# A change to a kernel

A Trainium2 kernel in raw Bass. Each change is traced through the code before it is run; then its result is given, and at the end why.

## The inputs

From the reference program:

~~~python
D_MODEL = 1024
BATCH = 1
SEQ = 1024
DEPTH = 1
DEC_BATCH = 8
DEC_SEQ = 4
PAST_LEN = 2048
PAGE_SIZE = 128
A_HEADS = 8
A_HD = 64
A_W = A_HEADS * A_HD
A_LORA_W = 64
A_LORA_A = 64
A_LORA_G = 128
LNX_EPS = 64e-5
L2_EPS = 1e-24
B_GROUPS = 4
B_GW = 128
B_W = B_GROUPS * B_GW
POOL_WINDOWS = (2, 4, 8, 16)
POOL_BUF = 15
C_HEADS = 8
C_HD = 64
C_W = C_HEADS * C_HD
C_KV = 2
C_HPG = C_HEADS // C_KV
C_KVW = C_KV * C_HD
CMP_BLOCK = 64
N_SEL = 16
WINDOW = 512
Q_BLOCK = 128
FORCE_SCORE = 1e4
NEG = -1e30
N_BUCKETS = 32
MAX_DIST = 128
N_MEM = 256
M_HEADS = 4
M_HD = 128
M_W = M_HEADS * M_HD
D_FF = 4 * D_MODEL
RMS_EPS = 1e-6
OFF_R = 0
OFF_WL = OFF_R + A_W
OFF_K = OFF_WL + A_LORA_W
OFF_V = OFF_K + A_W
OFF_AL = OFF_V + A_W
OFF_GL = OFF_AL + A_LORA_A
A_COLS = OFF_GL + A_LORA_G
OFF_POOL = A_COLS
OFF_Q = OFF_POOL + B_W
OFF_KV = OFF_Q + C_W
OFF_CG = OFF_KV + 6 * C_KVW
OFF_MG = OFF_CG + 3 * C_HEADS
N_IN = OFF_MG + 3 * D_MODEL
~~~

The reference program's inputs, by name, type and shape:

~~~text
x_prompt: float32 [1, 1024, 1024]
x_sample: float32 [8, 4, 1024]
state_rwkv: float32 [1, 8, 8, 64, 64]
state_shift: float32 [1, 8, 1792]
state_pool: float32 [1, 8, 15, 512]
cache_cmp_k: float32 [1, 160, 128, 2, 64]
cache_cmp_v: float32 [1, 160, 128, 2, 64]
cache_slc_k: float32 [1, 160, 128, 2, 64]
cache_slc_v: float32 [1, 160, 128, 2, 64]
cache_win_k: float32 [1, 8, 512, 2, 64]
cache_win_v: float32 [1, 8, 512, 2, 64]
cache_mem_k: float32 [1, 8, 256, 4, 128]
cache_mem_v: float32 [1, 8, 256, 4, 128]
page_table: int32 [8, 16]
mem_prompt: float32 [1, 256, 1024]
rel_bias: float32 [32, 8]
norm_mix_g: float32 [1, 1024]
w_in: float32 [1, 1024, 6680]
shift_mu: float32 [1, 1792]
rwkv_w0: float32 [1, 512]
rwkv_w2: float32 [1, 64, 512]
rwkv_a0: float32 [1, 512]
rwkv_a2: float32 [1, 64, 512]
rwkv_g2: float32 [1, 128, 512]
rwkv_kk: float32 [1, 512]
rwkv_ka: float32 [1, 512]
rwkv_rk: float32 [1, 8, 64]
rwkv_lnx_g: float32 [1, 512]
rwkv_lnx_b: float32 [1, 512]
pool_w: float32 [1, 4, 128, 128]
pool_scale: float32 [1, 512]
nsa_q_g: float32 [1, 64]
nsa_k_g: float32 [1, 3, 64]
w_br_a: float32 [1, 512, 1024]
w_br_b: float32 [1, 512, 1024]
w_br_c: float32 [1, 512, 1024]
w_out: float32 [1, 1024, 1024]
norm_memx_g: float32 [1, 1024]
norm_mem_g: float32 [1, 1024]
w_mq: float32 [1, 1024, 512]
w_mk: float32 [1, 1024, 512]
w_mv: float32 [1, 1024, 512]
mem_q_g: float32 [1, 128]
mem_k_g: float32 [1, 128]
w_mo: float32 [1, 512, 1024]
norm_ffn_g: float32 [1, 1024]
w_ff1: float32 [1, 1024, 4096]
w_ff2: float32 [1, 4096, 1024]
~~~

## The kernel

This version passes the check below. Parts that the changes do not touch are left out, as marked.

~~~python
from contextlib import ExitStack
import numpy as np
import concourse.bass as bass
from concourse import mybir
class Shared:
    pass
F32 = mybir.dt.float32
I32 = mybir.dt.int32
F32R = mybir.dt.float32r
ALU = mybir.AluOpType
ACT = mybir.ActivationFunctionType
AX = mybir.AxisListType
P = 128
D = 1024
KD = D // P
TP = 1024
DB, DT = 8, 4
TS = DB * DT
T = TP + TS
NC3 = 3
NW = T // NC3
TAIL = 15 + TS
T0 = T - TAIL
NTI = TP // P
# ... lines 25 to 30 left out
KVG = 768 + 24
# ... lines 32 to 144 left out
        sb = lambda name, shape: ctx.enter_context(nc.sbuf_tensor(name, shape, F32))
        xin, prow = nc.alloc_sbuf_tensor_at("xin", [P, 3, D], F32, offset=ahead.at), sb("prow", [NPAR, P])
        srow = nc.alloc_sbuf_tensor_at("srow", [DB, A_COLS], F32, offset=K.slab_at)
        sq, rstd = sb("fx_squares", [P, 2, KD, NW]), sb("fx_rstd", [P, 2, NW])
        block = ctx.enter_context(nc.Block())
# ... lines 150 to 206 left out
        def _(e):
            kept = K.x_dram.rearrange("p (k n) -> p k n", k=KD)
            for i in range(NTI + 1):
                e.wait_ge(s_xa, i + 1)
                e.wait_ge(s_xv, i + 1)
                e.dma_start(kept[:, :, P * i:P * i + ntok(i)], K.xT[:, :, P * i:P * i + ntok(i)]).then_inc(s_kept, 16)
            e.wait_ge(s_kept, 16 * (NTI + 1))
# ... lines 214 to 459 left out
    def _(e):
        for dst, src in moves:
            e.dma_start(dst, src).then_inc(s_moved, 16)
        e.wait_ge(s_moved, 16 * len(moves))
def stage_rms(nc, K, name, src, hi, lo, gain, ntok, moves=()):
# ... lines 465 to 467 left out
    with ctx:
        sq = ctx.enter_context(nc.sbuf_tensor(name + "_sq", [P, 2, KD, w], F32))
        rstd = ctx.enter_context(nc.sbuf_tensor(name + "_rstd", [P, 2, w], F32))
        block = ctx.enter_context(nc.Block())
# ... lines 472 to 490 left out
        def _(e):
            for c in range(nchunk):
                e.wait_ge(s_sq, c + 1)
                if c >= 2:
                    e.wait_ge(s_var, c - 1)
                for k in range(KD):
                    mm = e.matmul(K.ps[:, c % 2, 0:w], K.c("ones"), sq[:, c % 2, k, :], start=k == 0, stop=k == KD - 1)
                mm.then_inc(s_sum, 1)
# ... lines 499 to 518 left out
        def _(e):
            for m in range(nblk):
                e.activation(hi[:, m, :], src[:, m, :], ACT.Copy).then_inc(s_hi, 1)
        @block.vector
        def _(e):
            for m in range(nblk):
                e.wait_ge(s_hi, m + 1)
                e.tensor_tensor(lo[:, m, :], src[:, m, :], hi[:, m, :].bitcast(F32), ALU.subtract)
NRAW = 3
# ... lines 528 to 530 left out
    R.nraw, R.at = nraw, nc.sbuf_base
# ... lines 532 to 534 left out
def weight_slots(nc, K, ctx, tag, kb, nraw=NRAW, ahead=None):
# ... lines 536 to 546 left out
    at = 0
# ... lines 548 to 578 left out
        block = ctx.enter_context(nc.Block())
# ... lines 580 to 586 left out
        def _(e):
            for m in range(W.pre, count):
                load_block(e, W, m, [K.d["w_in"][0, :, c0:c0 + w] for c0, w in BLOCKS[first + m]])
            if shifted:
                e.dma_start(K.keep[:, :], K.d["keep"].partition_broadcast(P)).then_inc(s_keep, 16)
                e.wait_ge(s_keep, 16)
        @block.tensor
        def _(e):
            for m in range(count):
                e.wait_ge(W.s_lo, m + 1)
                if m >= 2:
                    e.wait_ge(s_raw, m - 1)
                product(e, K, W, m, xh, xl, 3 * (m % 2), range(KD)).then_inc(W.s_mm, 1)
# ... lines 600 to 649 left out
def stage_rwkv_prep(nc, K, xs, ld):
    KK, A, L = K.oA, K.oB, K.oC
    ctx = ExitStack()
    with ctx:
        w2 = ctx.enter_context(nc.sbuf_tensor("rw_w2a2", [P, 512], F32))
        sq = ctx.enter_context(nc.sbuf_tensor("rw_sq", [P, 2, T], F32))
        rt = ctx.enter_context(nc.sbuf_tensor("rw_root", [32 * NC3, NW], F32))
# ... lines 657 to 661 left out
        block = ctx.enter_context(nc.Block())
# ... lines 663 to 763 left out
        sb = lambda nm, sh: ctx.enter_context(nc.sbuf_tensor("sc" + tag + nm, sh, F32))
# ... lines 765 to 785 left out
        block = ctx.enter_context(nc.Block())
        sem = lambda nm: K.sem(f"sc{tag}_{nm}")
# ... lines 788 to 796 left out
        ps = K.ps
# ... lines 798 to 803 left out
        def part(b, at, w=32):
# ... lines 805 to 1097 left out
def stage_rwkv_prompt(nc, K, xs, ld, S0):
# ... lines 1099 to 1102 left out
    with ctx:
        sb = lambda nm, sh: ctx.enter_context(nc.sbuf_tensor("rs_" + nm, sh, F32))
# ... lines 1105 to 1113 left out
        block = ctx.enter_context(nc.Block())
        sem = lambda nm: K.sem("rs_" + nm)
# ... lines 1116 to 1122 left out
        ps = K.ps
# ... lines 1124 to 1128 left out
        def _(e):
            ident = K.c("ident")
            def turn_operands(c):
# ... lines 1132 to 1135 left out
                cs = slice(n * (c % 2), n * (c % 2) + n)
# ... lines 1137 to 1141 left out
            def scores(c, src, s_out):
                cs = slice(n * (c % 2), n * (c % 2) + n)
# ... lines 1144 to 1147 left out
            def turn_values(c):
                e.wait_ge(s_bt, c + 1)
                cs = slice(n * (c % 2), n * (c % 2) + n)
# ... lines 1151 to 1178 left out
            def rhs(c):
# ... lines 1180 to 1184 left out
                cs = slice(n * (c % 2), n * (c % 2) + n)
# ... lines 1186 to 1204 left out
            def outputs(c):
                cs = slice(n * (c % 2), n * (c % 2) + n)
# ... lines 1207 to 1420 left out
def stage_rwkv_states(nc, K, tag, S0, src, outs):
    nb = DB if tag == "S" else 1
    ctx = ExitStack()
    nm = f"st{tag}{'i' if src is not None else 'o'}"
    with ctx:
        rows = ctx.enter_context(nc.sbuf_tensor(nm + "rows", [64, nb, 8, 64], F32))
        low = ctx.enter_context(nc.sbuf_tensor(nm + "low", [64, nb, 8, 64], F32)) if outs is not None else None
        block = ctx.enter_context(nc.Block())
        s_in, s_t, s_c = K.sem(nm + "_in"), K.sem(nm + "_turned"), K.sem(nm + "_copied")
        s_low, s_out = K.sem(nm + "_lowered"), K.out_sem(nm + "_stored")
# ... lines 1431 to 1433 left out
            def _(e):
                e.dma_start(rows[:, :, :, :], src.rearrange("b h i j -> i b h j")).then_inc(s_in, 16)
            @block.tensor
            def _(e):
                e.wait_ge(s_in, 16)
                for b in range(nb):
                    if b >= 2:
                        e.wait_ge(s_c, b - 1)
                    for h in range(8):
                        mm = e.transpose(K.ps[0:64, b % 2, 64 * h:64 * h + 64], rows[:, b, h, :], K.c("ident")[0:64, 0:64])
                    mm.then_inc(s_t, 1)
            @block.vector
            def _(e):
                for b in range(nb):
                    e.wait_ge(s_t, b + 1)
                    for z in range(2):
                        e.tensor_copy(st4[64 * z:64 * z + 64, :, b, :],
                                      K.ps[0:64, b % 2, :].rearrange("p (c z d) -> p c z d", z=2, d=64)[:, :, z, :])
                    e.drain().then_inc(s_c, 1)
        else:
            @block.tensor
            def _(e):
                e.wait_ge(s_low, 1)
                for b in range(nb):
                    if b >= 2:
                        e.wait_ge(s_c, b - 1)
                    for h in range(8):
                        mm = e.transpose(K.ps[0:64, b % 2, 64 * h:64 * h + 64], low[:, b, h, :], K.c("ident")[0:64, 0:64])
                    mm.then_inc(s_t, 1)
            @block.vector
            def _(e):
                for z in range(2):
                    for b in range(nb):
                        e.tensor_copy(low[:, b, z::2, :], st4[64 * z:64 * z + 64, :, b, :])
                e.drain().then_inc(s_low, 1)
                for b in range(nb):
                    e.wait_ge(s_t, b + 1)
                    e.tensor_copy(rows[:, b, :, :], K.ps[0:64, b % 2, :].rearrange("p (h d) -> p h d", h=8)).then_inc(s_c, 1)
            @block.sync
            def _(e):
                e.wait_ge(s_c, nb)
                e.dma_start(outs.rearrange("b h i j -> i b h j"), rows[:, :, :, :]).then_inc(s_out, 16)
                e.wait_ge(s_out, 16)
def stage_rwkv_out(nc, K, xs, xs_at, moves, kv_raw):
    Y = K.oA
    ctx = ExitStack()
    with ctx:
# ... lines 1481 to 1483 left out
        sq = ctx.enter_context(nc.sbuf_tensor("ro_sq", [P, 2, T], F32))
        rkk = ctx.enter_context(nc.sbuf_tensor("ro_rk", [P, 2, T], F32))
        rt = ctx.enter_context(nc.sbuf_tensor("ro_root", [32 * NC3, NW], F32))
        block = ctx.enter_context(nc.Block())
# ... lines 1488 to 1494 left out
        def _(e):
            e.dma_start(g2[:, :], K.d["rwkv_g2"][0]).then_inc(s_w, 16)
            load_spread(e, K, spread, "H", s_w)
            for q in range(2):
                load_kv_piece(e, K, kv_raw, q, K.out_sem(f"kv_w_in{q}"))
        @block.scalar
        def _(e):
            e.activation(xs[:, B_G, :], xs[:, B_G, :], ACT.Sigmoid).then_inc(s_sg, 1)
            for c in range(4):
                e.wait_ge(s_cen, c + 1)
                if c >= 2:
                    e.wait_ge(s_var, c - 1)
                e.activation(sq[:, c % 2, :], Y[:, c, :], ACT.Square).then_inc(s_sq, 1)
            e.wait_ge(s_ve, 1)
            e.activation(rt[:, :], rt[:, :], ACT.Sqrt).then_inc(s_rt, 1)
        @block.tensor
        def _(e):
            hs = K.c("headsum")
            def over(z, lhs, rhs):
                for n in range(NC3):
                    mm = e.matmul(K.ps[:, 3 * z + n, 0:NW], lhs, rhs[:, NW * n:NW * n + NW], start=True, stop=True)
                return mm
# ... lines 1517 to 1576 left out
        def _(e):
            for dst, src in moves:
                e.dma_start(dst, src).then_inc(s_moved, 16)
            e.wait_ge(s_moved, 16 * len(moves))
def head_map(K, heads):
    at = CCOL["tochan" + heads][0]
# ... lines 1583 to 1589 left out
        mm = e.matmul(K.ps[32 * n:32 * n + 32, bank, 0:NW], pick, sq[:, NW * n:NW * n + NW],
                      start=c == 0, stop=c == 3)
# ... lines 1592 to 1594 left out
        mm = e.matmul(K.ps[:, bank + n, 0:NW], spread[32 * n:32 * n + 8, P * c:P * c + P], rt[32 * n:32 * n + 8, :],
                      start=True, stop=True)
    return mm
def stage_head_rms(nc, K, name, q, heads, width, gain, scale, moves):
    ctx = ExitStack()
    with ctx:
        sq = ctx.enter_context(nc.sbuf_tensor(name + "_sq", [P, 2, T], F32))
        rt = ctx.enter_context(nc.sbuf_tensor(name + "_root", [32 * NC3, NW], F32))
        spread = ctx.enter_context(nc.sbuf_tensor(name + "_to_channels", [32 * NC3, 4 * P], F32))
        block = ctx.enter_context(nc.Block())
# ... lines 1605 to 1607 left out
        def _(e):
            load_spread(e, K, spread, heads, s_map)
# ... lines 1610 to 1613 left out
        def _(e):
            for c in range(4):
                if c >= 2:
                    e.wait_ge(s_sum, c - 1)
                e.activation(sq[:, c % 2, :], q[:, c, :], ACT.Square).then_inc(s_sq, 1)
            e.wait_ge(s_me, 1)
            e.activation(rt[:, :], rt[:, :], ACT.Sqrt).then_inc(s_rt, 1)
# ... lines 1621 to 1654 left out
        block = ctx.enter_context(nc.Block())
# ... lines 1656 to 1715 left out
        def _(e):
            for q in range(8):
                e.wait_ge(s_hi, q + 1)
                k = 2 * (q % 4)
                e.tensor_tensor(wl[q // 4][:, k:k + 2, :], raw[:, q % 2, :, :], wh[q // 4][:, k:k + 2, :].bitcast(F32), ALU.subtract).then_inc(s_lo, 1)
            e.wait_ge(s_pg, 16 * DB)
            e.tensor_scalar(idx[:, :], pages[:, :], 8.0, K.c("eighth"), ALU.mult, ALU.add)
def stage_projections(nc, K, qT, EP, ES, kvt, xh, xl, ahead):
    ctx = ExitStack()
    with ctx:
        sb = lambda nm, sh: ctx.enter_context(nc.sbuf_tensor("pp_" + nm, sh, F32))
# ... lines 1727 to 1732 left out
        block = ctx.enter_context(nc.Block())
        sem = lambda nm: K.sem("pp_" + nm)
# ... lines 1735 to 1739 left out
        K.kv_stores = 6 + 4 + 2
# ... lines 1741 to 1759 left out
        def _(e):
            e.wait_ge(s_k, 1)
            for z in (4, 5):
                for b in range(DB):
                    e.dma_start(K.d["s_" + names[z]][0, b, 512 - DT:512].rearrange("t g d -> t (g d)"),
                                kvt[DT * b:DT * b + DT, NTI, P * z:P * z + P]).then_inc(s_rows, 16)
# ... lines 1766 to 1846 left out
        def _(e):
# ... lines 1848 to 1898 left out
            differences(2)
            low_block(e, W, 5)
# ... lines 1901 to 1912 stand in the diff
            "turned", "copied", "new_turned", "means", "squared", "summed", "mean_sq", "rooted"))
        s_nr, s_l, s_nt, s_vc, s_vr = (K.sem("nk_" + x) for x in ("near_shifted", "keys_low", "near_turned", "vc_copied", "vc_spread"))
# ... lines 1915 to 1918 left out
        s_tt, s_tc, s_tout, s_prow = K.sem("tail_turned"), K.sem("tail_copied"), K.out_sem("tail_stored"), K.out_sem("pool_rows_stored")
        pieces = [(b, at, c0, w) for b in range(NSHIFT) for at, (c0, w) in zip((0, 64), BLOCKS[b])]
        K.tail_stores = 2 * len(pieces) + 1
# ... lines 1922 to 1924 left out
        def _(e):
            load_spread(e, K, spread, "H", s_map)
            e.wait_ge(s_tc, 1)
            for b, at, c0, w in pieces:
                e.dma_start(K.d["p_state_shift"][0, :, c0:c0 + w], tail[14:15, b, at:at + w]).then_inc(s_tout, 16)
            for b, at, c0, w in pieces:
                e.dma_start(K.d["s_state_shift"][0, :, c0:c0 + w], tail[15 + DT - 1:TAIL:DT, b, at:at + w]).then_inc(s_tout, 16)
        @block.tensor
        def _(e):
# ... lines 1934 to 1964 left out
            e.matmul(K.ps[:, 5, 0:P], K.c("rep16")[0:16, :], vc[:, :], start=True, stop=True).then_inc(s_vr, 1)
# ... lines 1966 to 1984 left out
        def _(e):
            e.wait_ge(s_tc, 1)
            e.dma_start(K.d["p_state_pool"][0, 0].rearrange("t (b n) -> t b n", n=P), tail[0:15, B_POOL:B_Q, :]).then_inc(s_prow, 16)
# ... lines 1988 to 1994 stand in the diff
                e.tensor_copy(K.oB[:, g, 0:TP], EP[:, g, 15:])
                e.tensor_copy(K.oB[:, g, TP:T].rearrange("p (b t) -> p b t", t=DT), ES[:, g, :, 15:])
        @block.scalar
        def _(e):
            def keys(z):
                e.wait_ge(s_t, z + 1)
                cs = slice(512 * (z % 2), 512 * (z % 2) + 512)
                for g in range(2):
                    src = K.ps[64 * g:64 * g + 64, z, :]
                    e.activation(kh[0:64, z // 2, g, cs], src, ACT.Copy)
# ... lines 2005 to 2009 left out
            for c in range(4):
                if c >= 2:
                    e.wait_ge(s_qm, c - 1)
                e.activation(qsq[:, c % 2, :], qT[:, c, :], ACT.Square).then_inc(s_qs, 1)
# ... lines 2014 to 2016 left out
            e.activation(rt[:, :], rt[:, :], ACT.Sqrt).then_inc(s_r, 1)
# ... lines 2018 to 2025 left out
        def _(e):
# ... lines 2027 to 2057 left out
            e.tensor_copy(kwn[:, :], K.ps[:, 6, TS:2 * TS]).then_inc(s_nc, 1)
            for z in range(4):
                e.wait_ge(s_c, z + 1)
                cs = slice(512 * (z % 2), 512 * (z % 2) + 512)
                for g in range(2):
                    src, hi = K.ps[64 * g:64 * g + 64, z, :], kh[64 * g:64 * g + 64, z // 2, g, cs].bitcast(F32)
                    mm = e.tensor_tensor(kl[0:64, z // 2, g, cs], src, hi, ALU.subtract)
                mm.then_inc(s_l, 1)
            for c in range(4):
                e.wait_ge(s_qp, c + 1)
# ... lines 2068 to 2074 stand in the diff
    NPT = 4
    def tiles(i):
        return [("s", j) for j in range(i + 1)] + [("w", j) for j in range(max(0, i - 4), i + 1)]
    def shade(i, kind, j):
        return "near" if j >= i - 1 else "edge" if kind == "w" and j == i - 4 else ""
# ... lines 2080 to 2101 left out
    NG = len(spot)
    def plan(u):
        n = len(tiles(units[u][0]))
        at = {"shift": n - 2 if n >= 4 else n - 1, "turn": min(2, n - 1), "final": min(4, n - 1)}
        look = [[] for _ in range(n)]
        if u + 1 < NU:
            L = looks(u + 1)
            m = len(L) - (L[-1][0] == "cmpT")
# ... lines 2110 to 2113 left out
        return at, look
    ctx = ExitStack()
    with ctx:
# ... lines 2117 to 2134 stand in the diff
            ident = K.c("ident")
            done = {"turn": 0, "shift": 0}
# ... lines 2137 to 2169 left out
            def scores(G):
# ... lines 2171 to 2176 left out
                if G >= 2:
# ... lines 2178 to 2180 left out
                    else:
                        e.wait_ge(s_exp, G - 1)
                o = K.ps[:, G % 2, :]
                e.matmul(o, kh[:, z, g, P * j:P * j + P], QA[:, i % 2, 4 * g:4 * g + 4, :].rearrange("p h n -> p (h n)"), start=True, stop=False)
                e.matmul(o, kl[:, z, g, P * j:P * j + P], QB[:, u % 2, :], start=False, stop=True).then_inc(s_sc, 1)
            def values(G):
                u, k = spot[G]
                i, g = units[u]
                kind, j = tiles(i)[k]
                z = KINDS.index(kind)
                first = j == (0 if z == 0 else max(0, i - 4))
# ... lines 2192 to 2198 stand in the diff
                    e.wait_ge(s_fe, u)
                e.wait_ge(s_qb, done["shift"])
# ... lines 2201 to 2205 left out
            def final(u):
                i, g = units[u]
                e.wait_ge(s_scaled, u + 1)
                for b in range(2):
                    o = K.ps[:, 6, P * b:P * b + P]
                    for z in range(2):
                        e.matmul(o, O[:, z, 2 * b:2 * b + 2, :].rearrange("p a d -> p (a d)"), ident, start=z == 0, stop=False)
                    mm = e.matmul(o, vbd[:, P * (2 * g + b):P * (2 * g + b) + P], cT[:, i % 2, :], start=False, stop=True)
                mm.then_inc(s_fin, 1)
# ... lines 2215 to 2220 stand in the diff
                    G = gbase[u] + k
                    scores(G)
                    for c in when[k]:
                        look(u + 1, c)
                    if k == at["shift"] and u + 1 < NU:
                        shift(u + 1)
                    if G >= 2:
                        values(G - 2)
                    if k == at["turn"] and u >= 1:
                        turn(u - 1)
                    if k == at["final"] and u >= 1:
                        final(u - 1)
            values(NG - 2)
            values(NG - 1)
            turn(NU - 1)
            final(NU - 1)
        @block.vector
        def _(e):
            def queries_low(i):
                e.wait_ge(s_qh, 2 * i + 2)
                for pp in (0, 64):
                    src, at = qT[pp:pp + 64, :, P * i:P * i + P], QA[pp:pp + 64, i % 2, pp // 64::2, :]
                    mm = e.tensor_tensor(QA[64 - pp:128 - pp, i % 2, pp // 64::2, :], src, at.bitcast(F32), ALU.subtract)
                mm.then_inc(s_ql, 1)
            def see(u, c):
# ... lines 2246 to 2253 left out
                if form == "cmp":
# ... lines 2255 to 2259 left out
                    e.tensor_tensor(sc[:, :, :], sc[:, :, :], cm[:, :].unsqueeze(2).to_broadcast([P, 8, 16]), ALU.subtract).then_inc(s_ca, 1)
# ... lines 2261 to 2292 left out
            def negmax(u):
# ... lines 2294 to 2296 left out
                e.tensor_reduce(nm[:, u % 2, :, :], mx[:, u % 2, :, :, :], AX.X, ALU.max, negate=True).then_inc(s_nm, 1)
            def biased(G):
# ... lines 2299 to 2305 left out
                if G >= NPT:
                    e.wait_ge(s_val, G - NPT + 1)
# ... lines 2308 to 2310 left out
            def scale(u):
# ... lines 2312 to 2314 left out
                e.reciprocal(co[:, :, :], got[:, :, :, 64])
                e.drain()
                e.tensor_tensor(co[:, :, :], co[:, :, :], kvt[:, i, 776:KVG].rearrange("p (z h) -> p z h", z=2)[:, :, 4 * g:4 * g + 4], ALU.mult)
                e.drain()
                if u >= 1:
# ... lines 2320 to 2325 stand in the diff
            queries_low(0)
            e.drain()
            L = looks(0)
            for c in range(len(L)):
                if L[c][0] == "cmpT":
                    negmax(0)
# ... lines 2332 to 2351 left out
        def _(e):
            def queries_high(i, pp):
                if i >= 2:
                    e.wait_ge(s_sc, gbase[2 * i - 2])
                e.activation(QA[pp:pp + 64, i % 2, pp // 64::2, :], qT[pp:pp + 64, :, P * i:P * i + P], ACT.Copy).then_inc(s_qh, 1)
# ... lines 2357 to 2367 left out
            def exps(G):
                u, k = spot[G]
                i, g = units[u]
# ... lines 2371 to 2381 stand in the diff
                i, g = units[u]
                kind, j = tiles(i)[k]
# ... lines 2384 to 2386 left out
                e.wait_ge(s_val, G + 1)
# ... lines 2388 to 2390 left out
            def cmp_exps(i):
                e.wait_ge(s_ca, i + 1)
                e.activation(sc[:, :, :], sc[:, :, :], ACT.Exp).then_inc(s_ce, 1)
# ... lines 2394 to 2397 left out
                             ACT.Copy).then_inc(s_fe, 1)
            queries_high(0, 0)
# ... lines 2400 to 2405 stand in the diff
                i, g = units[u]
                at, when = plan(u)
                n = len(when)
                for k in range(n):
# ... lines 2410 to 2415 left out
                    if u + 1 < NU:
                        for z in range(2):
                            if k == min(2 + z, at["shift"]):
                                queries_again(u + 1, 64 * z)
                    if k == at["shift"] and u + 1 < NU:
                        shift(u + 1)
                    if G >= 2:
                        evacuate(G - 2)
                    if k == at["final"] and u >= 1:
                        final_out(u - 1)
            evacuate(NG - 2)
            evacuate(NG - 1)
            final_out(NU - 1)
        @block.sync
        def _(e):
            e.wait_ge(K.out_sem("kv_stored"), 16 * K.kv_stores)
# ... lines 2432 to 2437 stand in the diff
    with nc.sbuf_tensor("sr_gates", [TS, 24], F32) as gates, nc.Block() as block:
        s_hz = K.sem("sr_gates_by_head")
        s_g, s_b, s_r = K.sem("sr_rows_stored"), K.sem("sr_biases_in"), K.sem("sr_rows_in")
        @block.sync
        def _(e):
            v = K.bvec.tensor
            for t in range(DT):
                r = slice(t, P, DT)
                e.dma_start(bias[r, 0:SS], bass.AP(tensor=v, offset=REV - PAST - t, ap=[[0, 4], [BVL, 8], [1, SS]])).then_inc(s_b, 16)
                e.dma_start(bias[r, SS:SS + SWN], bass.AP(tensor=v, offset=REV - 512 - t, ap=[[0, 4], [BVL, 8], [1, SWN]])).then_inc(s_b, 16)
        @block.scalar
        def _(e):
            e.dma_start(K.gscr[:, 0:768], kvt[0:TS, NTI, 0:768]).then_inc(s_g, 16)
# ... lines 2451 to 2454 left out
            for q in range(2):
                for t in range(DT):
                    e.dma_start(grow[t:P:DT, q, :], bass.AP(tensor=g, offset=KVG * (16 * q + t) + 768, ap=[[DT * KVG, 4], [3, 8], [1, 3]])).then_inc(s_r, 16)
            for z, c0 in enumerate((384, 640)):
                e.dma_start(vnew[0:DT, :, z, :], bass.AP(tensor=g, offset=c0, ap=[[KVG, DT], [DT * KVG, DB], [1, P]])).then_inc(s_r, 16)
# ... lines 2460 to 2476 left out
def stage_sample_scores(nc, K, Qbd, bias, S, vcb, ksn, kwn, idx, KT, wk):
    ctx = ExitStack()
    with ctx:
        sb = lambda nm, sh: ctx.enter_context(nc.sbuf_tensor("ss_" + nm, sh, F32))
        ck, cv, sk = (sb(x, [P, 2, SLOTS * P]) for x in ("ck", "cv", "sk"))
        kc, sq, rt = sb("kc", [P, SCM]), sb("sq", [P, SCM]), sb("rt", [P, SCM])
        block = ctx.enter_context(nc.Block())
# ... lines 2484 to 2502 left out
        def _(e):
            for b in range(DB):
                if b >= 2:
                    e.wait_ge(s_t, NTG * (b - 1))
                e.dma_start(wk[:, b % 2, :, :], K.d["cache_win_k"][0, b].rearrange("(i p) g d -> p i (g d)", p=P)).then_inc(s_wk[b % 2], 16)
# ... lines 2508 to 2615 left out
def stage_sample_softmax(nc, K, S, coef, grow, moves):
    ctx = ExitStack()
    with ctx:
        sb = lambda nm, sh: ctx.enter_context(nc.sbuf_tensor("sx_" + nm, sh, F32))
        nm, sm, rc = sb("negmax", [P, 2, 3]), sb("sums", [P, 2, 3]), sb("rec", [P, 2, 3])
        pc, sc, s1, s2 = sb("pc", [P, SCM]), sb("score", [P, 33]), sb("left", [P, 33]), sb("left2", [P, 33])
        m1, m2 = sb("top", [P, 8]), sb("top2", [P, 8])
        block = ctx.enter_context(nc.Block())
# ... lines 2624 to 2627 left out
        def _(e):
            for dst, src in moves:
                e.dma_start(dst.bitcast(F32), src.bitcast(F32)).then_inc(K.out_sem("xn_again"), 16)
# ... lines 2631 to 2668 left out
        def _(e):
            for q in range(2):
                for n, z in enumerate((2, 1, 0)):
                    lo, hi = RNG[z]
                    e.wait_ge(s_mx, 3 * q + n + 1)
                    e.activation(S[:, q, lo:hi], S[:, q, lo:hi], ACT.Exp, bias=nm[:, q, z:z + 1], accum_out=sm[:, q, z:z + 1])
                    e.drain().then_inc(s_ex, 1)
        @block.tensor
        def _(e):
            for q in range(2):
                e.wait_ge(s_pc, q + 1)
                e.matmul(K.ps[:, q, 0:SCM], K.c("heads4"), pc[:, :], start=True, stop=True).then_inc(s_sc, 1)
def stage_sample_values(nc, K, S, coef, vcb, vnew, idx, spare):
    ctx = ExitStack()
    NB4 = 20
    with ctx:
        sb = lambda nm, sh: ctx.enter_context(nc.sbuf_tensor("sv_" + nm, sh, F32))
        sv = sb("v", [P, 3, SLOTS * P])
        low = lambda nm, sh, at: nc.alloc_sbuf_tensor_at("sv_" + nm, sh, F32, offset=spare + 4 * at)
        PT, wv = low("PT", [P, NB4, P], 0), low("wv", [P, 2, 4, P], NB4 * P)
        PN = low("PN", [SCM, 3, P], (NB4 + 8) * P)
        o1, o2 = low("o1", [P, P], (NB4 + 11) * P), low("o2", [P, 64], (NB4 + 12) * P)
        block = ctx.enter_context(nc.Block())
# ... lines 2692 to 2695 left out
        def _(e):
            for b in range(DB):
                if b >= 3:
                    e.wait_ge(s_used, b - 2)
                gather(e, sv[:, b % 3, :], K.d["cache_slc_v"], idx, b).then_inc(s_pgs[b % 3], 16)
        @block.sync
        def _(e):
            for b in range(DB):
                if b >= 2:
                    e.wait_ge(s_used, b - 1)
                e.dma_start(wv[:, b % 2, :, :], K.d["cache_win_v"][0, b].rearrange("(i p) g d -> p i (g d)", p=P)).then_inc(s_wv[b % 2], 16)
# ... lines 2707 to 2783 left out
        block = ctx.enter_context(nc.Block())
# ... lines 2785 to 2788 left out
        def _(e):
            for u in range(NU):
                m, br = u // 3, u % 3
                c0 = OFF_MG + D * br + P * m
                load_block(e, W, u, [K.d["w_in"][0, :, c0:c0 + P]])
                if u >= 2:
                    e.wait_ge(s_b, u - 1)
                e.dma_start(wb[:, u % 2, :, :], K.d[names[br]][0, :, P * m:P * m + P].rearrange("(k p) n -> p k n", p=P)).then_inc(s_bin[u % 2], 16)
# ... lines 2797 to 2844 left out
        block = ctx.enter_context(nc.Block())
# ... lines 2846 to 2849 left out
        def _(e):
            for m in range(nblk):
                load_block(e, W, m, [w(m)])
        @block.tensor
        def _(e):
            for m in range(nblk):
                e.wait_ge(W.s_lo, m + 1)
                if m >= 2:
                    e.wait_ge(s_out, m - 1)
                product(e, K, W, m, rh, rl, 3 * (m % 2), range(kb)).then_inc(W.s_mm, 1)
        @block.scalar
        def _(e):
            for m in range(nblk):
                high_block(e, W, m, m // NRAW + 1)
# ... lines 2864 to 2875 left out
def stage_merged_query(nc, K, w, wq, h, hh, hl, x, q, h_at, free_at):
    slot_bytes = 2 * KD * P * 4
    raw = nc.alloc_sbuf_tensor_at("mw_raw", [P, NRAW, KD, P], F32, offset=free_at)
    near = nc.alloc_sbuf_tensor_at("mw_slots", [P, 6, 2, KD, P], F32R, offset=free_at + NRAW * KD * P * 4)
    over = nc.alloc_sbuf_tensor_at("mw_slots_over_h", [P, 2, 2, KD, P], F32R, offset=h_at)
    sq = nc.alloc_sbuf_tensor_at("mw_squares", [P, KD, NW], F32, offset=h_at + 2 * slot_bytes + 512)
# ... lines 2882 to 2895 left out
        def _(e):
            for j in range(NB):
                if j >= NRAW:
                    e.wait_ge(s_wl, j - NRAW + 1)
                src = w(j) if j < KD else wq(j - KD)
                e.dma_start(raw[:, j % NRAW, :, :], src.rearrange("(k p) n -> p k n", p=P)).then_inc(s_in[j % NRAW], 16)
        @block.gpsimd
        def _(e):
            kept = K.x_dram.rearrange("p (k n) -> p k n", k=KD)
            for c in range(NC3):
                if c:
                    e.wait_ge(s_wl, 3 * c)
                e.dma_start(x[:, :, chunk(c)], kept[:, :, chunk(c)]).then_inc(s_x[c], 16)
# ... lines 2909 to 3059 left out
def stage_ffn(nc, K, xh, xl, x):
    GB = 4
    NG = 4 * D // P // GB
# ... lines 3063 to 3078 left out
        block = ctx.enter_context(nc.Block())
# ... lines 3080 to 3160 left out
def stage_mem_prompt(nc, K, q, mkT, mv, o):
    SC = P ** -0.5
    ctx = ExitStack()
    with ctx:
        sb = lambda nm, sh: ctx.enter_context(nc.sbuf_tensor("mp_" + nm, sh, F32))
        Pr = sb("probs", [P, 2, 4, 256])
        nm, sm = sb("negmax", [P, 2, 4]), sb("sums", [P, 2, 4])
        PT = sb("probsT", [P, 8, P])
        block = ctx.enter_context(nc.Block())
# ... lines 3170 to 3202 left out
        def _(e):
            def maxes(i):
# ... lines 3205 to 3233 left out
def stage_mem_sample(nc, K, q, o):
    SC = P ** -0.5
    ctx = ExitStack()
    with ctx:
        sb = lambda nm, sh: ctx.enter_context(nc.sbuf_tensor("ms_" + nm, sh, F32))
# ... lines 3239 to 3241 left out
        Pr, PT = sb("probs", [P, 256]), sb("probsT", [P, 2, P])
        nm, sm = sb("negmax", [P, 1]), sb("sums", [P, 1])
        o1 = sb("o1", [P, P])
        block = ctx.enter_context(nc.Block())
# ... lines 3246 to 3250 left out
        def _(e):
            for b in range(DB):
                if b >= 2:
                    e.wait_ge(s_t, b - 1)
                e.dma_start(kb[:, b % 2, :, :], K.d["cache_mem_k"][0, b].rearrange("(i p) h d -> p i (h d)", p=P)).then_inc(s_k[b % 2], 16)
                if b == 1:
                    for z in range(DB):
                        e.dma_start(vb[:, z, :, :], K.d["cache_mem_v"][0, z].rearrange("(i p) h d -> p i (h d)", p=P)).then_inc(s_v, 16)
# ... lines 3259 to 3337 left out
        block = ctx.enter_context(nc.Block())
# ... lines 3339 to 3341 left out
        def _(e):
            for i in range(NTI + 1):
                n = P if i < NTI else TS
                if i >= 2:
                    e.wait_ge(s_a, i - 1)
                    e.wait_ge(s_v, i - 1)
                for k in range(KD):
                    mm = e.transpose(K.ps[0:n, 2 * (i % 2) + k // 4, P * (k % 4):P * (k % 4) + P], x[:, k, P * i:P * i + n], K.c("ident"))
                mm.then_inc(s_t, 1)
        @block.scalar
        def _(e):
            for i in range(NTI + 1):
                n = P if i < NTI else TS
                e.wait_ge(s_t, i + 1)
                if i >= 3:
                    e.wait_ge(s_out[i % 3], 16 * (i // 3))
                e.activation(rows[0:n, i % 3, 0:512], K.ps[0:n, 2 * (i % 2), :], ACT.Copy).then_inc(s_a, 1)
        @block.vector
        def _(e):
            for i in range(NTI + 1):
                n = P if i < NTI else TS
                e.wait_ge(s_t, i + 1)
                if i >= 3:
                    e.wait_ge(s_out[i % 3], 16 * (i // 3))
                e.tensor_copy(rows[0:n, i % 3, 512:1024], K.ps[0:n, 2 * (i % 2) + 1, :]).then_inc(s_v, 1)
# ... lines 3367 to 3380 left out
        def _(e):
            e.memset(tile[:, :, :], 0.0)
def build(nc, aps):
    with ExitStack() as ctx:
        K = Shared()
        K.d = aps
        K.turn = {}
        K.n_prow = sum(2 if n in ("nsa_q_g", "kg_cmp") else 15 if n == "shift_mu" else 1 for n, _ in PARAMS)
        K.live = []
        def sem(name):
            K.live.append(nc.alloc_semaphore(name))
            return K.live[-1]
# ... lines 3393 to 3396 left out
        K.sem = sem
        stores = {n: nc.alloc_semaphore(n) for n in ("tail_stored", "kv_stored", "stPo_stored", "stSo_stored", "stSi_stored", "xn_again", "kv_w_in0", "kv_w_in1", "kv_rows_stored", "pool_rows_stored",
                                                      "mk_stored", "so_stored0", "so_stored1", "so_stored2")}
        K.out_sem = lambda name: stores[name]
        K.sems = lambda name, n: [K.sem(f"{name}{i}") for i in range(n)]
        K.c = lambda name: K.cst[:, CCOL[name][0]:CCOL[name][0] + CCOL[name][1]]
        K.p = lambda name, k: K.par[:, PCOL[name] + k:PCOL[name] + k + 1]
        sb = lambda name, shape: ctx.enter_context(nc.sbuf_tensor(name, shape, F32))
# ... lines 3405 to 3410 stand in the diff
        sb("slab", [P, 16, T])
        def on_slab(name, at, blocks, dtype=F32):
            return nc.alloc_sbuf_tensor_at(name, [P, blocks, T], dtype, offset=slab + at * T * 4)
        K.slab_at = slab
        K.oA, K.oB, K.oC = (on_slab(n, 4 * z, 4) for z, n in enumerate(("oA", "oB", "oC")))
        K.x_dram = nc.dram_tensor("x_channel_major", (P, KD * T), F32).ap()
        K.xh_dram = nc.dram_tensor("xn_high", (P, KD * T), F32R).ap()
        K.xl_dram = nc.dram_tensor("xn_low", (P, KD * T), F32R).ap()
        K.mkT_dram = nc.dram_tensor("mem_keys_turned", (P, 4 * 256), F32).ap()
        K.mv_dram = nc.dram_tensor("mem_values", (P, 2 * 512), F32).ap()
        K.bvec = nc.dram_tensor("bias_vectors", (8, BVL), F32).ap()
        K.gscr = nc.dram_tensor("sample_rows", (TS, KVG), F32).ap()
# ... lines 3423 to 3425 left out
        EP = nc.alloc_sbuf_tensor_at("pool_ext", [P, 4, 15 + TP], F32, offset=ext_at)
        ES = nc.alloc_sbuf_tensor_at("pool_exts", [P, 4, DB, 15 + DT], F32, offset=ext_at + 16640)
# ... lines 3428 to 3434 left out
        with nc.sbuf_tensor("xs", [P, NSHIFT, T], F32) as xs:
            xh, xl = on_slab("xn_h", 0, KD, F32R), on_slab("xn_l", KD, KD, F32R)
            ld = on_slab("ld", 12, 4)
            with ExitStack() as c0:
                ahead = raw_slots(nc, K, c0, "pj", KD, NRAW)
                with nc.sbuf_tensor("xT", [P, KD, T], F32) as K.xT:
# ... lines 3441 to 3445 left out
            with nc.sbuf_tensor("stP", [P, 4, 64], F32) as stP:
# ... lines 3447 to 3449 left out
            with nc.sbuf_tensor("stS", [P, 4, DB, 64], F32) as stS:
# ... lines 3451 to 3455 left out
        with ExitStack() as c1:
            s1 = lambda name, shape: c1.enter_context(nc.sbuf_tensor(name, shape, F32))
            kvt = s1("kvt", [P, NTI + 1, KVG])
            b31, ksn, kwn = s1("b31", [P, 8]), s1("ksn", [P, TS]), s1("kwn", [P, TS])
            qT = on_slab("qT", 12, 4)
            near_at = nc.sbuf_base
            near, cb = s1("near", [P, 8, 2 * P]), s1("cb", [P, 8, 30])
            idx = c1.enter_context(nc.sbuf_tensor("s_page_rows", [P, DB], mybir.dt.uint32))
            with ExitStack() as c2:
                sc = lambda name, shape: c2.enter_context(nc.sbuf_tensor(name, shape, F32))
                order = [B_POOL + g for g in range(4)] + [B_Q + c for c in range(4)]
                with ExitStack() as c3:
# ... lines 3468 to 3479 stand in the diff
                Ssc = sc("s_scores", [P, 2, SROW])
                coef, grow = sc("s_coef", [P, 2, 3]), sc("s_gates", [P, 2, 3])
                vnew, vcb = sc("s_vnew", [DT, DB, 2, P]), sc("s_vcb", [SCM, DB, P])
                Qbd = nc.alloc_sbuf_tensor_at("s_qbd", [P, DB, 32], F32, offset=near_at)
                wk = nc.alloc_sbuf_tensor_at("s_window_keys", [P, 2, 4, P], F32, offset=near_at + DB * 32 * 4)
                with nc.sbuf_tensor("s_bias", [P, SROW], F32) as bias:
                    stage_sample_rows(nc, K, kvt, qT, Qbd, bias, grow, vnew)
# ... lines 3487 to 3494 left out
        with nc.sbuf_tensor("h", [P, KD, T], F32) as h:
# ... lines 3496 to 3499 left out
        with ExitStack() as c1:
            sq = lambda name, shape: c1.enter_context(nc.sbuf_tensor(name, shape, F32))
# ... lines 3502 to 3548 left out
~~~

## The check

Each version is built for the chip and then run in the instruction-level simulator with its race detector on. The run must end, and the outputs must be finite and agree with the reference within bounds. A version can fail by a data race, a semaphore race, a deadlock, NaN or inf, wrong values, a read of memory that it has not written, or a refusal by the build. The simulator fills memory that was never written with NaN and refuses most reads of bytes that still belong to an earlier tile.

## Change 1, to the kernel above

~~~diff
--- before.py
+++ after.py
@@ -1901,12 +1901,12 @@
             differences(3)
             low_block(e, W, 6)
             low_block(e, W, 7)
-def stage_nsa_keys(nc, K, qT, kvt, kcd, vc, kh, kl, ksn, kwn, near, nearT, cb, b31, va, vbd, EP, ES, tail):
+def stage_nsa_keys(nc, K, qT, kvt, kcd, kh, kl, ksn, kwn, near, nearT, cb, b31, va, vbd, EP, ES, tail):
     scale = 0.125
     ctx = ExitStack()
     with ctx:
         sb = lambda nm, sh: ctx.enter_context(nc.sbuf_tensor("nk_" + nm, sh, F32))
-        kc, sq, rt = sb("kc", [P, 16]), sb("sq", [P, 16]), sb("rt", [P, 16])
+        vc, kc, sq, rt = sb("vc", [16, P]), sb("kc", [P, 16]), sb("sq", [P, 16]), sb("rt", [P, 16])
         qsq, qrt, spread = sb("q_sq", [P, 2, T]), sb("q_root", [32 * NC3, NW]), sb("q_to_channels", [32 * NC3, 4 * P])
         block = ctx.enter_context(nc.Block())
         s_t, s_c, s_new, s_m, s_sq, s_s, s_v, s_r = (K.sem("nk_" + x) for x in (
@@ -1988,7 +1988,8 @@
             for b in range(DB):
                 e.dma_start(K.d["s_state_pool"][0, b, 15 - DT:15, :].rearrange("t (b n) -> t b n", n=P),
                             tail[15 + DT * b:15 + DT * b + DT, B_POOL:B_Q, :]).then_inc(s_prow, 16)
-            e.memset(va[:, :, :, :, 64:65], 1.0)
+            one = K.c("ones")[:, 0:32].rearrange("p (z i g d) -> p z i g d", z=2, i=NTI, d=1)
+            e.tensor_copy(va[:, :, :, :, 64:65], one)
             for z in range(2):
                 e.tensor_copy(va[:, z, :, :, 0:64], kvt[:, 0:NTI, 384 + 256 * z:512 + 256 * z].rearrange("p i (g d) -> p i g d", g=2))
             for g in range(4):
@@ -2068,7 +2069,7 @@
                 b = qbank(c)
                 e.scalar_tensor_tensor(c3(qT[:, c, :]), c3(qT[:, c, :]), K.p("nsa_q_g", 0), K.ps[:, b:b + 3, 0:NW],
                                        ALU.mult, ALU.mult).then_inc(s_qu, 1)
-def stage_nsa_prompt(nc, K, qT, kvt, kcd, va, vbd, kh, kl, near, nearT, cb):
+def stage_nsa_prompt(nc, K, qT, kvt, kcd, va, vbd, kh, kl, near, nearT, cb, tail_at):
     units = [(i, g) for i in range(NTI) for g in range(2)]
     NU = len(units)
     KINDS = "sw"
@@ -2117,18 +2118,23 @@
         sb = lambda nm, sh, d=F32: ctx.enter_context(nc.sbuf_tensor("np_" + nm, sh, d))
         QA = sb("query_parts", [P, 2, 8, P], F32R)
         QB = sb("query_shift", [P, 2, 512], F32R)
+        PL = nc.alloc_sbuf_tensor_at("np_probs_low", [P, NPT, 512], F32R, offset=nc.sbuf_base)
         PT = sb("probsT", [P, NPT, 512])
+        over = lambda nm, sh, at, d=F32: nc.alloc_sbuf_tensor_at("np_" + nm, sh, d, offset=at)
+        PH = over("probs_high", [P, NPT, 512], tail_at, F32R)
+        vl = sb("values_low", [P, 2, NTI, 2, 65], F32R)
         OT = sb("outT", [65, 2, 512])
-        O = sb("out", [P, 2, 4, 64])
-        mx, nm = sb("maxes", [P, 2, 4, 2, 3]), sb("negmax", [P, 2, 4, 2])
-        co = sb("coef", [P, 2, 4])
-        sc, cT = sb("cmp_scores", [P, 8, 16]), sb("cmpT", [P, 2, P])
-        cm, cs = sb("cmp_max", [P, 8]), sb("cmp_sum", [P, 8])
+        O = over("out", [P, 2, 4, 64], K.utail_at)
+        mx, nm = over("maxes", [P, 2, 4, 2, 3], K.utail_at + 3072), over("negmax", [P, 2, 4, 2], K.utail_at + 3264)
+        co = over("coef", [P, 2, 4], K.utail_at + 3328)
+        sc, cT = over("cmp_scores", [P, 8, 16], tail_at + 8192), over("cmpT", [P, 2, P], K.utail_at + 2048)
+        cm, cs = over("cmp_max", [P, 8], tail_at + 8704), over("cmp_sum", [P, 8], tail_at + 8736)
         block = ctx.enter_context(nc.Block())
         s_qh, s_ql, s_clear, s_qb, s_look, s_seen, s_nm, s_cr = (K.sem("np_" + x) for x in (
             "queries_high", "queries_low", "shift_cleared", "shift_ready", "looked", "seen", "max", "shift_turned"))
         s_sc, s_add, s_exp, s_val, s_evac, s_turn, s_scaled, s_fin, s_fe = (K.sem("np_" + x) for x in (
             "scores", "biased", "exps", "values", "values_out", "turned", "scaled", "final", "final_out"))
+        s_low, s_vl = K.sem("np_probs_low_set"), K.sem("np_values_low_set")
         s_ca, s_ce, s_cp = (K.sem("np_cmp_" + x) for x in ("shifted", "exps", "weighted"))
         @block.tensor
         def _(e):
@@ -2192,7 +2198,11 @@
                 e.wait_ge(s_exp, G + 1)
                 if first and u >= 1:
                     e.wait_ge(s_evac, 2 * (u - 1) + z + 1)
-                e.matmul(K.ps[0:65, 2 + z, :], va[:, z, j, g, :], PT[:, G % NPT, :], start=first, stop=j == i).then_inc(s_val, 1)
+                o = K.ps[0:65, 2 + z, :]
+                e.matmul(o, va[:, z, j, g, :], PH[:, G % NPT, :], start=first, stop=False)
+                e.matmul(o, vl[:, z, j, g, :], PH[:, G % NPT, :], start=False, stop=False)
+                e.wait_ge(s_low, G + 1)
+                e.matmul(o, va[:, z, j, g, :], PL[:, G % NPT, :], start=False, stop=j == i).then_inc(s_val, 1)
             def turn(u):
                 e.wait_ge(s_evac, 2 * u + 2)
                 if u >= 1:
@@ -2215,6 +2225,7 @@
             for c in range(len(looks(0))):
                 look(0, c)
             shift(0)
+            e.wait_ge(s_vl, 1)
             for u in range(NU):
                 at, when = plan(u)
                 for k in range(len(when)):
@@ -2320,6 +2331,8 @@
                     e.wait_ge(s_fin, u)
                 e.tensor_tensor(O[:, :, :, :], got[:, :, :, 0:64], co[:, :, :].unsqueeze(3).to_broadcast([P, 2, 4, 64]),
                                 ALU.mult).then_inc(s_scaled, 1)
+            e.wait_ge(K.out_sem("tail_stored"), 16 * K.tail_stores)
+            e.wait_ge(K.out_sem("pool_rows_stored"), 16 * (1 + DB))
             e.tensor_scalar(QB[64:128, :, :].rearrange("p b (h n) -> p (b h) n", n=P),
                             K.c("ident")[64:128, :].unsqueeze(1).to_broadcast([64, 8, P]), 0.0, None, ALU.mult).then_inc(s_clear, 1)
             e.memset(mx[:, :, :, :, :], 3 * NEG)
@@ -2371,11 +2384,13 @@
                 kind, j = tiles(i)[k]
                 if shade(i, kind, j):
                     e.wait_ge(s_add, adds[G])
+                    e.activation(PH[:, G % NPT, :], PT[:, G % NPT, :], ACT.Exp)
                     e.activation(PT[:, G % NPT, :], PT[:, G % NPT, :], ACT.Exp).then_inc(s_exp, 1)
                 else:
                     e.wait_ge(s_sc, G + 1)
                     if G >= NPT:
                         e.wait_ge(s_val, G - NPT + 1)
+                    e.activation(PH[:, G % NPT, :], K.ps[:, G % 2, :], ACT.Exp)
                     e.activation(PT[:, G % NPT, :], K.ps[:, G % 2, :], ACT.Exp).then_inc(s_exp, 1)
             def evacuate(G):
                 u, k = spot[G]
@@ -2400,6 +2415,8 @@
             queries_high(0, 64)
             queries_again(0, 0)
             queries_again(0, 64)
+            e.wait_ge(K.out_sem("tail_stored"), 16 * K.tail_stores)
+            e.wait_ge(K.out_sem("pool_rows_stored"), 16 * (1 + DB))
             cmp_exps(0)
             shift(0)
             for u in range(NU):
@@ -2432,6 +2449,17 @@
             e.wait_ge(K.out_sem("tail_stored"), 16 * K.tail_stores)
             e.wait_ge(K.out_sem("kv_rows_stored"), 16 * 2 * DB)
             e.wait_ge(K.out_sem("pool_rows_stored"), 16 * (1 + DB))
+        @block.gpsimd
+        def _(e):
+            one = K.c("ones")[:, 0:32].rearrange("p (z i g d) -> p z i g d", z=2, i=NTI, d=1)
+            e.tensor_tensor(vl[:, :, :, :, 64:65], one, one, ALU.subtract)
+            for z in range(2):
+                mm = e.tensor_tensor(vl[:, z, :, :, 0:64], kvt[:, 0:NTI, 384 + 256 * z:512 + 256 * z].rearrange("p i (g d) -> p i g d", g=2),
+                                     va[:, z, :, :, 0:64].bitcast(F32), ALU.subtract)
+            mm.then_inc(s_vl, 1)
+            for G in range(NG):
+                e.wait_ge(s_exp, G + 1)
+                e.tensor_tensor(PL[:, G % NPT, :], PT[:, G % NPT, :], PH[:, G % NPT, :].bitcast(F32), ALU.subtract).then_inc(s_low, 1)
 SS, SWN, SCM = PAST + DT, 512 + DT, 32
 SROW = SS + SWN + SCM
 def stage_sample_rows(nc, K, kvt, qT, Qbd, bias, grow, vnew):
@@ -3405,6 +3433,7 @@
         K.ps = ctx.enter_context(nc.psum_tensor("ps", [P, 8, 512], F32))
         K.cst = sb("cst", [P, RESIDENT])
         K.par = sb("par", [P, NPAR + 4])
+        K.utail_at = -(-nc.sbuf_base // 32) * 32
         K.utail = sb("utail", [P, B_Q, TAIL])
         K.shT = sb("shT", [P, NSHIFT, DB])
         slab = nc.sbuf_base
@@ -3468,12 +3497,14 @@
                     ahead = raw_slots(nc, K, c3, "pp", KD, 2)
                     stage_kv(nc, K, kvt, xh2, xl2, near, cb, b31, idx, kv_raw, kv_high1, kv_low1, ahead, order)
                     stage_projections(nc, K, qT, EP, ES, kvt, xh2, xl2, ahead)
+                tail_at = -(-nc.sbuf_base // 32) * 32
                 tail = sc("tail_rows", [TAIL, B_Q, P])
-                kcd, vc = sc("kcd", [P, 2, 16]), sc("vc", [16, P])
+                kcd = sc("kcd", [P, 2, 16])
                 kh, kl = (c2.enter_context(nc.sbuf_tensor(n, [P, 2, 2, TP], F32R)) for n in ("keys_high", "keys_low"))
-                nearT, va, vbd = sc("near_turned", [P, 2, 8, P]), sc("values_ones", [P, 2, NTI, 2, 65]), sc("vc_by_head", [P, 512])
-                stage_nsa_keys(nc, K, qT, kvt, kcd, vc, kh, kl, ksn, kwn, near, nearT, cb, b31, va, vbd, EP, ES, tail)
-                stage_nsa_prompt(nc, K, qT, kvt, kcd, va, vbd, kh, kl, near, nearT, cb)
+                va = c2.enter_context(nc.sbuf_tensor("values_ones", [P, 2, NTI, 2, 65], F32R))
+                nearT, vbd = sc("near_turned", [P, 2, 8, P]), sc("vc_by_head", [P, 512])
+                stage_nsa_keys(nc, K, qT, kvt, kcd, kh, kl, ksn, kwn, near, nearT, cb, b31, va, vbd, EP, ES, tail)
+                stage_nsa_prompt(nc, K, qT, kvt, kcd, va, vbd, kh, kl, near, nearT, cb, tail_at)
             reuse_semaphores()
             with ExitStack() as c2:
                 sc = lambda name, shape: c2.enter_context(nc.sbuf_tensor(name, shape, F32))
~~~

### Trace

1. The diff, hunk by hunk.
 - `stage_nsa_keys`: `vc` becomes a local `nk_vc` [16,128], and the argument goes.
 - `va`'s ones column: `memset` becomes a `tensor_copy` from `K.c("ones")[:, 0:32]`.
 - `stage_nsa_prompt` allocations: `PL` at `nc.sbuf_base`, `PT` after it, `PH` at `tail_at`, new `vl`. `O, cT, mx, nm, co` go over `utail`; `sc, cm, cs` go over `tail`.
 - New semaphores `s_low`, `s_vl`.
 - PE `values`: three matmuls in bank 2+z, waiting on `s_low`; one wait on `s_vl`.
 - Vector and scalar: waits on `tail_stored` and `pool_rows_stored`.
 - `exps`: an extra Exp into `PH`.
 - A gpsimd block makes `vl` and `PL`.
 - `build`: `K.utail_at`, `tail_at`, `va` as F32R.

2. Does `PL` share bytes with `PT`? `alloc_sbuf_tensor_at` does not appear to move the base: `near_at = nc.sbuf_base` is followed by `near`, and `Qbd` is later placed there; `slab` is handled alike. QA is 2·8·128·4 = 8192 B and QB is 4096 B, so the base stays 32-aligned and `PT` starts exactly at `PL`. The subtraction `PL = PT - PH` is therefore in place, element on element. PE no longer reads `PT` under that name, only `PH` and `PL`, so losing `PT` after the subtraction costs nothing.

3. Slot reuse, NPT = 4. At G=0, ACT writes PH[0] then PT[0], and `s_exp` becomes 1. Gpsimd waits for 1, overwrites slot 0 with the low part, and `s_low` becomes 1. PE `values(0)` waits `s_exp` ≥ 1, issues two matmuls on PH[0], waits `s_low` ≥ 1, and its third matmul raises `s_val` to 1. At G=4 the unshaded branch waits `s_val` ≥ 1 before either Exp. That value follows the PE reads of PH[0] and PL[0], and through `s_low` it follows gpsimd's reads too. The shaded branch waits `s_add`, and vector's `biased` has `if G >= NPT: e.wait_ge(s_val, G - NPT + 1)`, so the same chain covers PT and PH. Gpsimd's write at G=4 waits `s_exp` ≥ 5, later still. The last G is alike: `values(NG - 1)` waits `s_low` ≥ NG, and the gpsimd loop reaches NG.

4. Can `s_exp` rise before the PH Exp has landed? The increment sits on the second activation of the pair. ScalarE is a strict FIFO by the Trainium skill's TensorE page, and the second streams behind the first, so its completion covers the first. In the shaded branch the first Exp only reads PT and the second overwrites it in place.

5. PSUM banks 0 and 1: ACT now reads a bank twice, but `s_exp` is on the second read, and PE's `scores(G)` waits `s_exp` ≥ G−1 before rewriting it. In the shaded case vector is the reader, and the lines there are partly left out. Banks 2 and 3: `start=first` only on the first of three matmuls, `stop=j == i` only on the last. Each z keeps its own bank, so no second group's clear falls in between. The wait before a new unit's first matmul, `s_evac`, still precedes it.

6. Is there a cycle? PE waits gpsimd, gpsimd waits only ACT, and ACT waits `s_sc`, or `s_add`, and `s_val` of four tiles back. At step G, PE has issued scores(G) before values(G−2), and exps(G−2) needs at most `s_val` ≥ G−5. No ring forms. `e.wait_ge(s_vl, 1)` stands after `shift(0)`; gpsimd produces it with no wait ahead.

7. Overlay sizes. A_COLS = 1792 gives 14 blocks with the two 64-wide pieces paired; 4 pool blocks bring B_Q to 18. `tail` is 18·128·4 = 9216 B: PH 0–8192, sc to 8704, cm to 8736, cs to 8768. `utail` is 18·47·4 = 3384 B: O 0–2048, cT to 3072, mx to 3264, nm to 3328, co to 3360. All fit and none overlap.

8. Do the tail stores still read when PH or sc is written? They are DMAs started in `stage_nsa_keys`, and a Block end need not cover them. Vector waits both full counts before its first statement in the main sequence, `QB` clearing, hence before sc, cm and mx. ACT waits both before `cmp_exps(0)`; ahead of that only `queries_high` and `queries_again` run, which belong to the query tiles. The counts, 16·(2·pieces+1) and 16·9, are the ones `block.sync` already waits for, and full totals cannot be met early. Gpsimd and PE write nothing over `tail`.

9. `utail` readers: the tail transposes belong to the earlier stage's engines, which end before this Block. Its other uses are left out.

10. `vc`: the printed reader is the `rep16` matmul inside the keys stage. The prompt uses `vbd`, and its signature never had `vc`. The local scope is enough.

11. `va` and `vl`. `ones[:, 0:32]` with z=2, i=8, d=1 gives g=2, matching the column's shape. The block is 128 wide, as a stationary operand with 128 outputs needs. Its value being 1.0 lies in left-out lines; the RMS stage's matmul is a sum. `vl` ones column is one−one = 0, and the others are kvt − va, fully written. Partitions agree and nothing is in PSUM, so gpsimd may run it. `mm.then_inc(s_vl)` is on the last of three; each Q7 core takes its instructions in turn and the completion joins all eight, so the earlier two are covered. F32R results from an elementwise subtraction already occur for `kl`; a gpsimd F32R output has no printed precedent, and the Trainium skill does not say it is barred. PH and PL against `va` and `vl` are F32R on both sides.

12. Arithmetic: va·PH + vl·PH + va·PL omits only vl·PL, and column 64 sums PH + PL, the full probability. Accuracy stays close to fp32.

13. Space: prompt gains vl 8320 B and loses 3936 B of overlaid tiles and 512 B of `vc`, net +3872 B. The visible tiles sum to about 203,000 B against about 212,992 usable, leaving roughly 10,000 B for `cst` and `par`, whose sizes are left out. Nothing printed puts it over.

14. Weighing. No fault followed to failure. The riskiest new access is ACT's write of PH over `tail` and the slot reuse of PL over PT; the two store waits before `cmp_exps(0)` close the first and `e.wait_ge(s_val, G - NPT + 1)` closes the second. Remaining doubts are space and gpsimd's F32R writes. The version is expected to pass.

Verdict before the run: it passes the check (chance of passing: 77 in 100).

### Result

The version passed the check. It also gave the right result on a Trainium2 chip.

## Why change 1 passed

A near version failed with a data race:

~~~text
RaceCondition: Single-core race (core 0)
READ(pool_ext_53) without proper synchronization with prior op WRITE(nk_q_sq) which is Activation instruction #435, but this READ is only synchronized with Activation instructions through #433.
Prior Instruction I-10470 : ACT Activation out=[dt.float32@nk_q_sq_set+1056:[[2112, 128], [1, 1056]]] in=[dt.float32@qT_8752_set+1056:[[4224, 128], [1, 1056]], 0, 1, 0] func=ActivationFunctionType.Square  update:S[nk_q_squared]++1
Current Instruction I-10457 :  PL TensorCopy out=[dt.float32@oB_50_set:[[4224, 128], [1, 1024]]] in=[dt.float32@pool_ext_53_set+15:[[4156, 128], [1, 1024]]] 
~~~

From that version to this one (the hunks that bear on the fault; 5 others are left out):

~~~diff
--- before.py
+++ after.py
@@ -1991,11 +1991,6 @@
             one = K.c("ones")[:, 0:32].rearrange("p (z i g d) -> p z i g d", z=2, i=NTI, d=1)
             e.tensor_copy(va[:, :, :, :, 64:65], one)
-            e.tensor_tensor(vl[:, :, :, :, 64:65], one, one, ALU.subtract)
             for z in range(2):
                 e.tensor_copy(va[:, z, :, :, 0:64], kvt[:, 0:NTI, 384 + 256 * z:512 + 256 * z].rearrange("p i (g d) -> p i g d", g=2))
-            e.drain()
-            for z in range(2):
-                e.tensor_tensor(vl[:, z, :, :, 0:64], kvt[:, 0:NTI, 384 + 256 * z:512 + 256 * z].rearrange("p i (g d) -> p i g d", g=2),
-                                va[:, z, :, :, 0:64].bitcast(F32), ALU.subtract)
             for g in range(4):
                 e.tensor_copy(K.oB[:, g, 0:TP], EP[:, g, 15:])
@@ -2128,4 +2123,5 @@
         over = lambda nm, sh, at, d=F32: nc.alloc_sbuf_tensor_at("np_" + nm, sh, d, offset=at)
         PH = over("probs_high", [P, NPT, 512], tail_at, F32R)
+        vl = sb("values_low", [P, 2, NTI, 2, 65], F32R)
         OT = sb("outT", [65, 2, 512])
         O = over("out", [P, 2, 4, 64], K.utail_at)
@@ -2230,4 +2226,5 @@
                 look(0, c)
             shift(0)
+            e.wait_ge(s_vl, 1)
             for u in range(NU):
                 at, when = plan(u)
@@ -2455,4 +2452,10 @@
         @block.gpsimd
         def _(e):
+            one = K.c("ones")[:, 0:32].rearrange("p (z i g d) -> p z i g d", z=2, i=NTI, d=1)
+            e.tensor_tensor(vl[:, :, :, :, 64:65], one, one, ALU.subtract)
+            for z in range(2):
+                mm = e.tensor_tensor(vl[:, z, :, :, 0:64], kvt[:, 0:NTI, 384 + 256 * z:512 + 256 * z].rearrange("p i (g d) -> p i g d", g=2),
+                                     va[:, z, :, :, 0:64].bitcast(F32), ALU.subtract)
+            mm.then_inc(s_vl, 1)
             for G in range(NG):
                 e.wait_ge(s_exp, G + 1)
@@ -3499,8 +3502,8 @@
                 kcd = sc("kcd", [P, 2, 16])
                 kh, kl = (c2.enter_context(nc.sbuf_tensor(n, [P, 2, 2, TP], F32R)) for n in ("keys_high", "keys_low"))
-                va, vl = (c2.enter_context(nc.sbuf_tensor(n, [P, 2, NTI, 2, 65], F32R)) for n in ("values_ones", "values_low"))
+                va = c2.enter_context(nc.sbuf_tensor("values_ones", [P, 2, NTI, 2, 65], F32R))
                 nearT, vbd = sc("near_turned", [P, 2, 8, P]), sc("vc_by_head", [P, 512])
-                stage_nsa_keys(nc, K, qT, kvt, kcd, kh, kl, ksn, kwn, near, nearT, cb, b31, va, vl, vbd, EP, ES, tail)
-                stage_nsa_prompt(nc, K, qT, kvt, kcd, va, vl, vbd, kh, kl, near, nearT, cb, tail_at)
+                stage_nsa_keys(nc, K, qT, kvt, kcd, kh, kl, ksn, kwn, near, nearT, cb, b31, va, vbd, EP, ES, tail)
+                stage_nsa_prompt(nc, K, qT, kvt, kcd, va, vbd, kh, kl, near, nearT, cb, tail_at)
             reuse_semaphores()
             with ExitStack() as c2:
~~~

The easiest place to break was the memory of the keys stage, not the new arithmetic. `EP` is pinned by `alloc_sbuf_tensor_at("pool_ext", ..., offset=ext_at)`, while `nk_q_sq` sits wherever the running allocation puts it. The stage's Pool block still copies `EP[:, g, 15:]` into `K.oB` while ACT writes `qsq[:, c % 2, :]`, and no printed wait orders the two.

The near version allocated `va, vl` together before `stage_nsa_keys`. `vl` takes 2·8·2·65·4 = 8320 bytes, so every `nk_` tile rose by that much. The message names the pair: I-10470, the Square into `nk_q_sq_set+1056` (c = 1), against I-10457, Pool's read of `pool_ext_53`. The rule comes from the message: a read of bytes whose prior write is not ordered with it is a race.

Here `vl = sb("values_low", ...)` stands in `stage_nsa_prompt`, and its Pool subtractions moved there too, handed to the PE by `s_vl`. The keys stage then keeps its old footprint: `vc` (512 bytes) only moved from the outer scope to the first `nk_` tile, so `nk_q_sq` starts where it did in the passing kernel, padding aside. The exact value of `ext_at` is left out.

The trace in hindsight. No step decided the real risk: the keys stage's tiles against the pinned `EP` were never examined. Step 10 keeps `vc` by its readers and step 13 sums only the prompt stage; its figures recount (8320 − 3936 − 512 = 3872, about 203,000). Steps 2, 3, 7 and 8 correctly close the new overlays and slot reuse.

Step 6 is incomplete: its ACT waits, "`s_val` of four tiles back", omit `evacuate`'s `e.wait_ge(s_val, G + 1)`. At step G, `evacuate(G - 2)` needs G − 1, which `values(G - 2)` supplies, so no ring forms.

Steps 7, 9, 11 and 13 leaned on left-out lines (`BLOCKS`, other `utail` uses, the value of `ones`, constant sizes). The pass settles space, Pool's F32R writes and the result on the tested inputs.

To carry over. When a change adds or moves a tile across a stage's scope, add up where that stage's running allocations end against tiles pinned with `alloc_sbuf_tensor_at` that the stage still reads.
